# A change to a kernel

A Trainium2 kernel in Tile for eight cores. Each change is traced through the code before it is run; then its result is given, and at the end why.

## The inputs

From the reference program:

~~~python
D_MODEL = 1024
BATCH = 1
SEQ = 512
DEPTH = 1
GRID_W = 64
CTX_LEN = 256
HEAD_DIM = 64
A_HEADS = 4
A_KV_HEADS = 2
A_WIDTH = A_HEADS * HEAD_DIM
A_KV_WIDTH = A_KV_HEADS * HEAD_DIM
HY_WIDTH = 256
HY_ORDER = 2
HY_IN = (HY_ORDER + 1) * HY_WIDTH
HY_BANDS = 16
HY_EMB_DIM = 1 + 2 * HY_BANDS
HY_HIDDEN = 64
HY_FILTER_CH = 2 * HY_ORDER * HY_WIDTH
HY_FAST_DECAY = 0.3
HY_SLOW_DECAY = 1.5
HY_TARGET = 1e-2
D_HEADS = 4
D_VALUE_DIM = 2 * HEAD_DIM
D_WIDTH = D_HEADS * D_VALUE_DIM
D_QK_WIDTH = D_HEADS * 2 * HEAD_DIM
MIX_WIDTH = A_WIDTH + HY_WIDTH + D_WIDTH
IN_SPLITS = (A_WIDTH, A_WIDTH + A_KV_WIDTH, A_WIDTH + 2 * A_KV_WIDTH, A_WIDTH + 2 * A_KV_WIDTH + HY_IN, A_WIDTH + 2 * A_KV_WIDTH + HY_IN + D_QK_WIDTH, A_WIDTH + 2 * A_KV_WIDTH + HY_IN + 2 * D_QK_WIDTH)
IN_WIDTH = A_WIDTH + 2 * A_KV_WIDTH + HY_IN + 2 * D_QK_WIDTH + D_WIDTH
D_FF = 2816
ROPE_THETA = 10000.0
Q_BLOCK = 128
EPS = 1e-6
kernel_name = 'hybrid_parallel_heads_flow_block'
~~~

## The kernel

This version passes the check below. Parts that the changes do not touch are left out, as marked.

~~~python
import math
import ml_dtypes
import numpy as np
import concourse.bass as bass
from concourse import mybir
F32 = mybir.dt.float32
F32R = mybir.dt.float32r
BF16 = mybir.dt.bfloat16
ACT = mybir.ActivationFunctionType
ALU = mybir.AluOpType
AX = mybir.AxisListType
EPS = 1e-6
# ... lines 13 to 25 left out
def _tables():
    t = np.arange(512)
    inv = 10000.0 ** (-np.arange(16, dtype=np.float32) / 16)
    ang = np.concatenate([(t // 64)[:, None] * inv, (t % 64)[:, None] * inv], -1).astype(np.float32)
    rope = np.zeros((128, 2, 72), np.float32)
    for p in range(128):
        f = (p % 64) // 2
        if f < 16:
            rope[p, 0, 0:8], rope[p, 1, 0:8] = np.cos(ang)[::64, f], np.sin(ang)[::64, f]
        else:
            rope[p, 0, 8:], rope[p, 1, 8:] = np.cos(ang)[:64, f], np.sin(ang)[:64, f]
    om = 2 * math.pi * (np.arange(512) + 0.5) / 1024
    th = om[:, None] * (t + 0.5)[None, :]
    dft = np.stack([np.cos(th), np.sin(th)], 1).astype(ml_dtypes.bfloat16)
    ph = (om / 2).reshape(4, 128).T
    rot = np.stack([np.cos(ph), np.sin(ph)], 1).astype(np.float32)
    tt = (t / 511.0).astype(np.float32)
    w = (2.0 * math.pi * t / 512).astype(np.float32)
    bands = np.linspace(1e-4, 15, 16).astype(np.float32)
    z = np.concatenate([tt[None], np.cos(bands[:, None] * w), -np.sin(bands[:, None] * w)], 0).astype(np.float32)
    dl = np.linspace(math.log(1e-2) / 1.5, math.log(1e-2) / 0.3, 256).astype(np.float32)
    decay = np.exp(-tt[:, None] * np.abs(dl)[None]).astype(np.float32)
    ident = np.eye(128, dtype=np.float32)
    L = np.zeros((128, 128), np.float32)
    for i in range(64):
        L[2 * i + 1, 2 * i] = -1.0
        L[2 * i, 2 * i + 1] = 1.0
    bo = np.zeros((128, 128), np.float32)
    bo[:64, :64] = 1
    bo[64:, 64:] = 1
    msk = np.zeros((128, 3, 128), np.float32)
# ... lines 57 to 73 stand in the diff
    kvh = pid // 4
    V, S, G, T, Q = nc.vector, nc.scalar, nc.gpsimd, nc.tensor, nc.sync
    with (
        tc.sbuf_pool(name="sb", bufs=1) as sb,
# ... lines 78 to 83 stand in the diff
        def tl(name, shape, dt=F32, on=None, at=0):
            size = int(np.prod(shape[1:])) * (2 if dt == BF16 else 4)
            size = (size + 31) // 32 * 32
            if on is None:
                off = top[0]
                top[0] += size
                REG[name] = (off, size)
            else:
                off = REG[on][0] + at
                assert at + size <= REG[on][1], (name, on, at, size, REG[on])
                REG[name] = (off, size)
            return sb.tile(shape, dt, name=name, offset=off)
        def tmp(tag, shape, dt=F32, bufs=None):
            nb = {"f512": 4, "k0": 1, "sq": 1, "rk": 1, "jk": 1}.get(tag, bufs)
            return wk.tile(shape, dt, name=tag, tag=tag, **({"bufs": nb} if nb else {}))
        def psw(shape=(128, 1024), dt=F32):
            return pw.tile(list(shape), dt, name="w", tag="w")
        def psb(shape=(128, 512), dt=F32):
# ... lines 102 to 107 stand in the diff
        S.dma_start(out=v1[0:8, :], in_=ins["c"][0].rearrange("(k p) -> k p", p=128))
        S.dma_start(out=v1[8:16, :], in_=ins["c_ctx"][:].rearrange("(k p) -> k p", p=128))
# ... lines 110 to 117 stand in the diff
        win = ins["w_in"][0]
# ... lines 119 to 165 stand in the diff
        V.tensor_copy(onesr[:], onesf[:])
        m4f = tl("m4f", [96, 4], F32)
        V.memset(m4f[:], 0.0)
        V.memset(m4f[0:64, 0:2], 1.0)
# ... lines 170 to 196 stand in the diff
        V.tensor_tensor(sl[:], v1T[:, 0:16], sg[:], op=ALU.mult)
        s4v = s4[:].rearrange("p k (v h) -> p v k h", v=2)
        slv = sl[:].rearrange("p (v k) -> p v k", v=2)
        V.tensor_copy(s4v[:, :, :, 0], slv)
        V.tensor_tensor(s4v[:, :, :, 1], slv, s4v[:, :, :, 0], op=ALU.subtract)
        V.tensor_copy(mine[:, 0:768].rearrange("p (k j) -> p k j", k=8), pxt[:])
        pA = psb([128, 2, 4])
        for b in range(2):
            for k in range(8):
                mm(pA[:, b, :], wmA[:, k, b * 128:(b + 1) * 128], s4[:, k, :], k == 0, k == 7)
        mA = tl("mA", [128, 2, 2])
        V.tensor_reduce(mA[:], pA[:].rearrange("p b (v h) -> p b v h", v=2), axis=AX.X, op=ALU.add)
        V.tensor_tensor(mA[:], mA[:], v1T[:, 24:26].unsqueeze(2).to_broadcast([128, 2, 2]), op=ALU.add)
        EA = tl("EA", [128, 8, 4])
# ... lines 211 to 218 stand in the diff
        lw(96, 128, head * 128 + 1280)
        lw(480, 64, kvh * 64 + 384)
# ... lines 221 to 247 stand in the diff
            Q.dma_start(out=woX[64 + 32 * h:96 + 32 * h, h], in_=wout[256:512, :].rearrange("(k p) n -> p k n", p=32))
        wmB = tl("wmB", [128, 8, 4, 128], BF16)
        for j in range(4):
            Q.dma_start(out=wmB[:, :, j, :], in_=wmod[:, bass.ds(pid * 128 + (2048 + 1024 * j), 128)].rearrange("(k p) n -> p k n", p=128))
# ... lines 252 to 286 stand in the diff
        V.scalar_tensor_tensor(am[:], scv, 1.0, v1T[:, 16:24].unsqueeze(2).to_broadcast([128, 8, 2]), op0=ALU.add, op1=ALU.mult)
        sh4 = tl("sh4", [128, 8, 2, 2], BF16)
        V.tensor_copy(sh4[:, :, :, 0], shv)
        V.tensor_tensor(sh4[:, :, :, 1], shv, sh4[:, :, :, 0], op=ALU.subtract)
        WH = tl("WH", [128, 8, 672], BF16)
        WL = tl("WL", [128, 8, 384], BF16)
        CH = tl("CH", [128, 8, 448], BF16)
# ... lines 294 to 376 stand in the diff
            mm(pss[:, 0:nl], bones[:], sq[:, 0:nl], True, False)
            mm(pss[:, 0:nl], onesr[0:4, :], rel, False, True)
# ... lines 379 to 384 stand in the diff
            t1 = tmp("f512", [128, 512])
            G.tensor_tensor(t1[:, 0:nl], k0f[:, 0:nl], gc, op=ALU.mult)
            t2 = tmp("f512", [128, 512])
            V.tensor_tensor(t2[:, 0:nl], psx[:, 0:nl], sn, op=ALU.mult)
# ... lines 389 to 415 stand in the diff
        for i in range(4):
            mm(pf[:, i, :], h2f[0:65, i * 128:(i + 1) * 128], fw3f[:])
        hf = tl("hf", [128, 4, 4, 32])
# ... lines 419 to 424 stand in the diff
        V.tensor_reduce(hn[:], pn[:].rearrange("p (t d o) -> p o t d", t=4, d=2), axis=AX.XY, op=ALU.add)
        V.tensor_scalar(hn[:], hn[:], EPS, 512.0, op0=ALU.add, op1=ALU.mult)
        V.reciprocal(hn[:], hn[:])
# ... lines 428 to 510 stand in the diff
        S.activation(le[:], ls[:], ACT.Exp)
# ... lines 512 to 530 stand in the diff
                    for f in range(4):
                        mm(q[:, t, :], dft[:, f, a, t * 128:(t + 1) * 128], y[:, a, f, :], a == 0 and f == 0, a == 1 and f == 3)
            V.tensor_tensor(dst, q[:], gate, op=ALU.mult)
        def scores(q, k):
            p = psw()
            mm(p[:, 0:512], q, k[:, 0:512])
            mm(p[:, 512:768], q, k[:, 512:768])
            ng = tmp("ng", [128, 1], bufs=4)
            V.tensor_reduce(ng[:], p[:, 0:768], axis=AX.X, op=ALU.max, negate=True)
            pr = tmp("pr", [128, 768], BF16)
            rsum = tmp("rsum", [128, 1], bufs=4)
            S.activation(pr[:], p[:, 0:768], ACT.Exp, bias=ng[:], accum_out=rsum[:])
            return pr, rsum
        def values(pr, rsum, vcols, nv):
            pt = psb([128, 6, 128], BF16)
# ... lines 546 to 562 left out
        def out_a(t, pr, rsum):
# ... lines 564 to 566 left out
            jk = tmp("jka", [128, 64])
# ... lines 568 to 574 left out
        def out_d1(t, od, pr, rsum):
            po1, rc1 = values(pr, rsum, 64, 128)
            c1 = tmp("c1", [128, 1])
            V.tensor_tensor(c1[:], rc1[:], nlam[:], op=ALU.mult)
            V.scalar_tensor_tensor(od[:], po1[:, 0:128], c1[:], od[:], op0=ALU.mult, op1=ALU.add)
            jk = tmp("jkd", [128, 128])
# ... lines 581 to 620 left out
        EX = tl("EX", [128, 8, 6])
# ... lines 622 to 627 left out
        for t in range(4):
            r0 = 64 + 32 * (t // 2)
            c0 = 256 + 128 * (t % 2)
            T.transpose(pY[r0:r0 + 32, c0:c0 + 128], yhb[:, t, :], ident, tile_position=(0, r0))
        V.tensor_copy(yT[:], pY[:])
        with tc.collective(replica_groups=GROUPS, shared_outs=[EX[:], EY[:]], sems=2) as cc:
            s1, s2 = cc.sems
            i1 = cc.remote_dma_broadcast_einops(EX[:], sx[:], remote_sem=s1, repeat="R p f -> S p R f")
            i2 = cc.remote_dma_broadcast_einops(EY[:], yT[:], remote_sem=s2, repeat="R p f -> S p R f")
            cc.wait_inc(s1, i1, acquire=[EX[:]])
            cc.wait_inc(s2, i2, acquire=[EY[:]])
# ... lines 639 to 670 left out
        xg = tl("xg", [128, 513], BF16, on="WL", at=0)
# ... lines 672 to 678 left out
        ES = tl("ES", [128, 8, 4])
        EH = tl("EH", [128, 8, 513], BF16, on="WH", at=0)
        with tc.collective(replica_groups=GROUPS, shared_outs=[ES[:], EH[:]], sems=2) as cc:
            s1, s2 = cc.sems
            i1 = cc.remote_dma_broadcast_einops(ES[:], s2t[:], remote_sem=s1, repeat="R p f -> S p R f")
            i2 = cc.remote_dma_broadcast_einops(EH[:], xg[:], remote_sem=s2, repeat="R p f -> S p R f")
            cc.wait_inc(s1, i1, acquire=[ES[:]])
            cc.wait_inc(s2, i2, acquire=[EH[:]])
# ... lines 687 to 716 left out
        for b, (c0, n) in enumerate(blk):
# ... lines 718 to 720 left out
            pv = psb()
            for k in range(8):
                mm(pv[0:n, :], wup[:, k, 352 + c0:352 + c0 + n], hh[:, k, :], k == 0, k == 7)
            src, w0, w1, w2, bc = wcol[b]
# ... lines 725 to 741 left out
        ED = tl("ED", [128, 8, 512], BF16, on="WH", at=0)
        with tc.collective(replica_groups=GROUPS, shared_outs=[ED[:]], sems=1) as cc:
            (s1,) = cc.sems
            i1 = cc.remote_dma_broadcast_einops(ED[:], dn[:].rearrange("p s t f -> p s (t f)"), remote_sem=s1, rearrange="R p S f -> S p R f")
            cc.wait_inc(s1, i1, acquire=[ED[:]])
# ... lines 747 to 753 left out
        EO = tl("EO", [128, 4, 8, 128], BF16, on="dft", at=0)
        with tc.collective(replica_groups=GROUPS, shared_outs=[EO[:]], sems=1) as cc:
            (s1,) = cc.sems
            i1 = cc.remote_dma_broadcast_einops(EO[:], fb[:], remote_sem=s1, repeat="R p t f -> S p t R f")
            cc.wait_inc(s1, i1, acquire=[EO[:]])
        Q.dma_start(out=outs[0][0].rearrange("(t p) n -> p t n", p=128), in_=EO[:].rearrange("p t r f -> p t (r f)"))
~~~

## The check

Each version is built for the chip and then run in the instruction-level simulator with its race detector on. The run must end, and the outputs must be finite and agree with the reference within bounds. A version can fail by a data race, a semaphore race, a deadlock, NaN or inf, wrong values, a read of memory that it has not written, or a refusal by the build. The simulator fills memory that was never written with NaN and refuses most reads of bytes that still belong to an earlier tile. Tile gives a tile its slot at its first write; tiles of one tag take their slots in the order in which the code first writes them, while other ready work may be reordered; a deadlock over slots is found when the kernel is built.

## Change 1, to the kernel above

~~~diff
--- before.py
+++ after.py
@@ -57,17 +57,18 @@
     msk[:, 0, :64] = 1
     msk[:, 1, 64:96] = 1
     msk[:, 2, 96:] = 1
-    cst = np.concatenate([ident, L, bo, msk.reshape(128, 384)], 1).astype(ml_dtypes.bfloat16)
-    return rope, dft, rot, z, decay, cst
+    cst = np.concatenate([L, bo, msk.reshape(128, 384)], 1).astype(ml_dtypes.bfloat16)
+    return rope, dft, rot, z, decay, cst, ident.astype(ml_dtypes.bfloat16)
 def kernel(tc, ins, outs):
     nc = tc.nc
-    rope_h, dft_h, rot_h, z_h, decay_h, cst_h = _tables()
+    rope_h, dft_h, rot_h, z_h, decay_h, cst_h, id_h = _tables()
     rope_d = nc.inline_tensor(rope_h, "ropetab")
     dft_d = nc.inline_tensor(dft_h, "dfttab")
     rot_d = nc.inline_tensor(rot_h, "rottab")
     z_d = nc.inline_tensor(z_h, "ztab")
     decay_d = nc.inline_tensor(decay_h, "decaytab")
     cst_d = nc.inline_tensor(cst_h, "csttab")
+    id_d = nc.inline_tensor(id_h, "idtab")
     pid = nc.partition_id()
     half = pid % 2
     head = pid // 2
@@ -78,6 +79,7 @@
         tc.sbuf_pool(name="wk", bufs=2) as wk,
         tc.psum_pool(name="pw", bufs=2) as pw,
         tc.psum_pool(name="pb", bufs=4) as pb,
+        tc.manual_schedule(),
     ):
         REG = {}
         top = [0]
@@ -102,6 +104,9 @@
             return pb.tile(list(shape), dt, name="b", tag="b")
         def mm(o, l, r, st=True, sp=True):
             T.matmul(o, l, r, start=st, stop=sp)
+        ident_t = tl("ident_t", [128, 128], BF16)
+        S.dma_start(out=ident_t[:], in_=id_d[:, :])
+        ident = ident_t[:]
         xt = tl("xt", [96, 1024], BF16)
         Q.dma_start(out=xt[0:64, :], in_=ins["x"][0])
         v1 = tl("v1", [26, 128], BF16)
@@ -110,8 +115,7 @@
         Q.dma_start(out=xt[64:96, :], in_=ins["ctx"][0])
         S.dma_start(out=v1[16:24, :], in_=ins["norm1_g"][0].rearrange("(k p) -> k p", p=128))
         S.dma_start(out=v1[24:26, :], in_=ins["b_mod"][0, bass.ds(pid * 256, 256)].rearrange("(k p) -> k p", p=128))
-        cst = tl("cst", [128, 768], BF16)
-        Q.dma_start(out=cst[:], in_=cst_d[:, :])
+        S.preload_act_table_set("natural_log_exp_and_others")
         wmod = ins["w_mod"][0]
         wmA = tl("wmA", [128, 8, 256], BF16)
         Q.dma_start(out=wmA[:], in_=wmod[:, bass.ds(pid * 256, 256)].rearrange("(k p) n -> p k n", p=128))
@@ -119,47 +123,33 @@
         wi = tl("wi", [128, 8, 672], BF16)
         def lw(c0, n, off):
             Q.dma_start(out=wi[:, :, c0:c0 + n], in_=win[:, bass.ds(off, n)].rearrange("(k p) n -> p k n", p=128))
-        zt = tl("zt", [128, 512], F32)
-        G.dma_start(out=zt[0:33, :], in_=z_d[:, :])
-        fw1b = tl("fw1b", [33, 64], BF16)
-        G.dma_start(out=fw1b[:], in_=ins["hy_fw1"][0])
         v4 = tl("v4", [3, 64], BF16)
         G.dma_start(out=v4[0:1, :], in_=ins["hy_fb1"][:, :])
         G.dma_start(out=v4[1:2, :], in_=ins["hy_fb2"][:, :])
         G.dma_start(out=v4[2:3, :], in_=ins["hy_freq"][:, :])
+        fw1b = tl("fw1b", [33, 64], BF16)
+        G.dma_start(out=fw1b[:], in_=ins["hy_fw1"][0])
+        zt = tl("zt", [128, 512], F32)
+        G.dma_start(out=zt[0:33, :], in_=z_d[:, :])
         fw2b = tl("fw2b", [64, 64], BF16)
         G.dma_start(out=fw2b[:], in_=ins["hy_fw2"][0])
         lw(352, 128, head * 128 + 1792)
         lw(288, 64, kvh * 64 + 256)
         lw(224, 64, head * 64)
+        cst = tl("cst", [128, 640], BF16)
+        masks = cst[:, 256:640].rearrange("p (a b) -> p a b", a=3)
+        Q.dma_start(out=cst[:, 0:256], in_=cst_d[:, 0:256])
         v2 = tl("v2", [24, 128], BF16)
+        rt = tl("rt", [128, 2, 72], F32)
+        Q.dma_start(out=rt[:], in_=rope_d[:, :, :])
         Q.dma_start(out=v2[0:1, :].rearrange("p (a n) -> p a n", a=2), in_=ins["kn_d"][:, :].unsqueeze(1).to_broadcast([1, 2, 64]))
         Q.dma_start(out=v2[1:2, 0:64], in_=ins["qn_a"][:, :])
         Q.dma_start(out=v2[1:2, 64:128], in_=ins["kn_a"][:, :])
         Q.dma_start(out=v2[2:3, :].rearrange("p (a n) -> p a n", a=2), in_=ins["qn_d"][:, :].unsqueeze(1).to_broadcast([1, 2, 64]))
-        Q.dma_start(out=v2[3:4, :], in_=ins["norm2_g"][:, :])
-        Q.dma_start(out=v2[4:8, :], in_=ins["b_mod"][0].rearrange("(j n) -> j n", n=1024)[2:6, bass.ds(pid * 128, 128)])
-        for tap in range(3):
-            Q.dma_start(out=v2[8 + 2 * tap:10 + 2 * tap, :], in_=ins["ffn_conv_w"][0, tap, 0:256].rearrange("(b n) -> b n", b=2))
-        Q.dma_start(out=v2[14:16, :], in_=ins["ffn_conv_b"][0, 0:256].rearrange("(b n) -> b n", b=2))
-        Q.dma_start(out=v2[16:24, :], in_=ins["g_out"][0].rearrange("(b n) -> b n", b=8))
-        rot = tl("rot", [128, 2, 4], F32)
-        Q.dma_start(out=rot[:], in_=rot_d[:, :, :])
-        rt = tl("rt", [128, 2, 72], F32)
-        Q.dma_start(out=rt[:], in_=rope_d[:, :, :])
-        fw3b = tl("fw3b", [65, 4, 32], BF16)
-        Q.dma_start(out=fw3b[0:64], in_=ins["hy_fw3"][0].rearrange("k (g c) -> k g c", g=4)[:, :, bass.ds(pid * 32, 32)])
-        Q.dma_start(out=fw3b[64:65], in_=ins["hy_fb3"][:, :].rearrange("k (g c) -> k g c", g=4)[:, :, bass.ds(pid * 32, 32)])
-        dec = tl("dec", [128, 4, 32], F32)
-        Q.dma_start(out=dec[:], in_=decay_d[:, bass.ds(pid * 32, 32)].rearrange("(k p) c -> p k c", p=128))
+        epst = tl("epst", [128, 1], F32)
+        V.memset(epst[:], EPS)
         one1 = tl("one1", [128, 1], F32)
         V.memset(one1[:], 1.0)
-        warm = tl("warm", [128, 1], F32)
-        S.activation(warm[:], one1[:], ACT.Ln)
-        epst = tl("epst", [128, 1], F32)
-        V.memset(epst[:], EPS)
-        ident = cst[:, 0:128]
-        masks = cst[:, 384:768].rearrange("p (a b) -> p a b", a=3)
         onesf = tl("onesf", [128, 128], F32)
         V.memset(onesf[:], 1.0)
         onesr = tl("onesr", [128, 128], F32R)
@@ -170,27 +160,34 @@
         V.memset(m4f[64:96, 2:4], 1.0)
         m4 = tl("m4", [96, 4], F32R)
         V.tensor_copy(m4[:], m4f[:])
+        mine = tl("mine", [128, 770], BF16)
+        V.memset(mine[96:128, 768:770], 0.0)
+        identf = tl("identf", [128, 128], F32)
+        V.tensor_copy(identf[:], ident)
+        identf = identf[:]
+        h1 = tl("h1", [128, 512])
+        h2f = tl("h2f", [128, 512])
+        G.memset(h2f[64:65, :], 1.0)
+        woX = tl("woX", [128, 2, 8, 128], BF16)
+        u0 = tl("u0", [96, 514])
+        V.memset(u0[:, 0:1], 0.0)
+        V.memset(u0[:, 513:514], 0.0)
         def vec_t(src, r, w, name):
             p = psb([128, 128], BF16)
             T.transpose(p[0:w, 0:r], src, ident[0:r, 0:r])
             o = tl(name, [w, r], F32)
             V.tensor_copy(o[:], p[0:w, 0:r])
             return o
-        mine = tl("mine", [128, 770], BF16)
-        V.memset(mine[96:128, 768:770], 0.0)
         XC = tl("XC", [128, 8, 768], BF16)
+        v1T = vec_t(v1[:], 26, 128, "v1T")
+        sg = tl("sg", [128, 16])
+        S.activation(sg[:], v1T[:, 0:16], ACT.Exp, scale=-1.0)
         jk = tl("jk0", [96, 1024], BF16, on="XC", at=0)
         S.activation(jk[:], xt[:], ACT.Square, accum_out=mine[0:96, 768:770].bitcast(F32))
-        v1T = vec_t(v1[:], 26, 128, "v1T")
         pxt = psb([128, 8, 96], BF16)
         for k in range(8):
             T.transpose(pxt[:, k, :], xt[:, k * 128:(k + 1) * 128], ident[0:96, 0:96])
-        identf = tl("identf", [128, 128], F32)
-        V.tensor_copy(identf[:], ident)
-        identf = identf[:]
         s4 = tl("s4", [128, 8, 4], BF16)
-        sg = tl("sg", [128, 16])
-        S.activation(sg[:], v1T[:, 0:16], ACT.Exp, scale=-1.0)
         V.tensor_scalar(sg[:], sg[:], 1.0, None, op0=ALU.add)
         V.reciprocal(sg[:], sg[:])
         sl = tl("sl", [128, 16])
@@ -211,8 +208,8 @@
         XG = tl("XG", [128, 8, 770], BF16)
         with tc.collective(replica_groups=GROUPS, shared_outs=[EA[:], XG[:]], sems=2) as cc:
             s1, s2 = cc.sems
+            i1 = cc.remote_dma_broadcast_einops(EA[:], mA[:].rearrange("p a b -> p (a b)"), remote_sem=s1, repeat="R p f -> S p R f")
             i2 = cc.remote_dma_broadcast_einops(XG[:], mine[:], remote_sem=s2, repeat="R p f -> S p R f")
-            i1 = cc.remote_dma_broadcast_einops(EA[:], mA[:].rearrange("p a b -> p (a b)"), remote_sem=s1, repeat="R p f -> S p R f")
             cc.wait_inc(s1, i1, acquire=[EA[:]])
             cc.wait_inc(s2, i2, acquire=[XG[:]])
         V.memset(wi[0:1, 0, 96:97], 0.0)
@@ -221,27 +218,40 @@
         lw(544, 128, head * 128 + 2304)
         for j in range(3):
             lw(32 * j, 32, pid * 32 + (512 + 256 * j))
-        dft = tl("dft", [128, 4, 2, 512], BF16)
-        Q.dma_start(out=dft[:], in_=dft_d[:, :, :].rearrange("(k p) a f -> p k a f", p=128))
+        fw3b = tl("fw3b", [65, 4, 32], BF16)
+        Q.dma_start(out=fw3b[0:64], in_=ins["hy_fw3"][0].rearrange("k (g c) -> k g c", g=4)[:, :, bass.ds(pid * 32, 32)])
+        Q.dma_start(out=fw3b[64:65], in_=ins["hy_fb3"][:, :].rearrange("k (g c) -> k g c", g=4)[:, :, bass.ds(pid * 32, 32)])
+        dec = tl("dec", [128, 4, 32], F32)
+        Q.dma_start(out=dec[:], in_=decay_d[:, bass.ds(pid * 32, 32)].rearrange("(k p) c -> p k c", p=128))
+        rot = tl("rot", [128, 2, 4], F32)
+        Q.dma_start(out=rot[:], in_=rot_d[:, :, :])
+        Q.dma_start(out=v2[3:4, :], in_=ins["norm2_g"][:, :])
+        Q.dma_start(out=v2[4:8, :], in_=ins["b_mod"][0].rearrange("(j n) -> j n", n=1024)[2:6, bass.ds(pid * 128, 128)])
+        for tap in range(3):
+            Q.dma_start(out=v2[8 + 2 * tap:10 + 2 * tap, :], in_=ins["ffn_conv_w"][0, tap, 0:256].rearrange("(b n) -> b n", b=2))
+        Q.dma_start(out=v2[14:16, :], in_=ins["ffn_conv_b"][0, 0:256].rearrange("(b n) -> b n", b=2))
+        Q.dma_start(out=v2[16:24, :], in_=ins["g_out"][0].rearrange("(b n) -> b n", b=8))
         v3 = tl("v3", [8, 96], BF16)
         Q.dma_start(out=v3[0:3, :].rearrange("t (g c) -> t g c", g=3), in_=ins["hy_conv_w"][0].rearrange("t (g c) -> t g c", g=3)[:, :, bass.ds(pid * 32, 32)])
         Q.dma_start(out=v3[3:4, :].rearrange("t (g c) -> t g c", g=3), in_=ins["hy_conv_b"][:, :].rearrange("t (g c) -> t g c", g=3)[:, :, bass.ds(pid * 32, 32)])
+        dft = tl("dft", [128, 4, 2, 512], BF16)
+        Q.dma_start(out=dft[:], in_=dft_d[:, :, :].rearrange("(k p) a f -> p k a f", p=128))
         Q.dma_start(out=v3[4:7, :], in_=ins["ffn_conv_w"][0, :, 256:352])
         Q.dma_start(out=v3[7:8, :], in_=ins["ffn_conv_b"][:, 256:352])
+        hbias = tl("hbias", [128, 2, 32], BF16)
+        Q.dma_start(out=hbias[:], in_=ins["hy_bias"][0:1].to_broadcast([128, 2, 32]))
+        Q.dma_start(out=cst[:, 256:640], in_=cst_d[:, 256:640])
+        lamv = tl("lamv", [128, 4, 64], BF16)
+        for j, n in enumerate(("lam_q1", "lam_k1", "lam_q2", "lam_k2")):
+            Q.dma_start(out=lamv[:, j, :], in_=ins[n][0:1, :].to_broadcast([128, 64]))
         v5 = tl("v5", [8, 128], BF16)
         for h in range(2):
             Q.dma_start(out=v5[:].rearrange("(a g) n -> a g n", g=2)[:, h, 0:64], in_=ins["g_out"][0, 0:256].rearrange("(b n) -> b n", b=4))
         for h in range(2):
             Q.dma_start(out=v5[:, 64 + 32 * h:96 + 32 * h], in_=ins["g_out"][0, 256:512].rearrange("(b n) -> b n", b=8))
-        lamv = tl("lamv", [128, 4, 64], BF16)
-        for j, n in enumerate(("lam_q1", "lam_k1", "lam_q2", "lam_k2")):
-            Q.dma_start(out=lamv[:, j, :], in_=ins[n][0:1, :].to_broadcast([128, 64]))
-        hbias = tl("hbias", [128, 2, 32], BF16)
-        Q.dma_start(out=hbias[:], in_=ins["hy_bias"][0:1].to_broadcast([128, 2, 32]))
         wout = ins["w_out"][0]
         woD = tl("woD", [128, 4, 128], BF16)
         Q.dma_start(out=woD[:], in_=wout[512:1024, :].rearrange("(k p) n -> p k n", p=128))
-        woX = tl("woX", [128, 2, 8, 128], BF16)
         G.memset(woX[:], 0.0)
         for h in range(2):
             Q.dma_start(out=woX[0:64, h].rearrange("p (a g) n -> p a g n", g=2)[:, :, h, :], in_=wout[0:256, :].rearrange("(k p) n -> p k n", p=64))
@@ -252,35 +262,43 @@
         wup = tl("wup", [128, 8, 704], BF16)
         for j in range(2):
             Q.dma_start(out=wup[:, :, j * 352:(j + 1) * 352], in_=ins["w_up"][0][:, bass.ds(pid * 352 + 2816 * j, 352)].rearrange("(k p) n -> p k n", p=128))
-        wdn = tl("wdn", [128, 3, 1024], BF16)
-        Q.dma_start(out=wdn[:, 0:2, :], in_=ins["w_down"][0, 0:256, :].rearrange("(k p) n -> p k n", p=128))
-        Q.dma_start(out=wdn[0:96, 2, :], in_=ins["w_down"][0, 256:352, :])
-        v4T = vec_t(v4[:], 3, 64, "v4T")
         fw1f = tl("fw1f", [33, 64])
         V.tensor_copy(fw1f[:], fw1b[:])
         fw2f = tl("fw2f", [64, 64])
         V.tensor_copy(fw2f[:], fw2b[:])
+        v4T = vec_t(v4[:], 3, 64, "v4T")
         frq = tl("frq", [64, 1])
         V.tensor_scalar(frq[:], v4T[:, 2:3], 1.0 / (2 * math.pi), None, op0=ALU.mult)
-        h1 = tl("h1", [128, 512])
-        h2f = tl("h2f", [128, 512])
-        V.memset(h2f[64:65, :], 1.0)
-        def sine(dst, ps, bias):
+        def sine(dst, ps, bias, E):
             u = tmp("f512", [128, 512])
             u = u[0:64]
             V.tensor_scalar(u[:], ps, bias, frq[:], op0=ALU.add, op1=ALU.mult)
             n = tmp("f512", [128, 512])
             n = n[0:64]
-            V.tensor_scalar(n[:], u[:], 12582912.0, None, op0=ALU.add)
-            V.tensor_scalar(n[:], n[:], 12582912.0, None, op0=ALU.subtract)
-            V.tensor_tensor(u[:], u[:], n[:], op=ALU.subtract)
-            S.activation(dst, u[:], ACT.Sin, scale=6.2831850)
+            E.tensor_scalar(n[:], u[:], 12582912.0, None, op0=ALU.add)
+            E.tensor_scalar(n[:], n[:], 12582912.0, None, op0=ALU.subtract)
+            E.tensor_tensor(u[:], u[:], n[:], op=ALU.subtract)
+            return lambda: S.activation(dst, u[:], ACT.Sin, scale=6.2831850)
         p = psb()
         mm(p[0:64, :], fw1f[:], zt[0:33, :])
-        sine(h1[0:64, :], p[0:64, :], v4T[:, 0:1])
-        p = psb()
-        mm(p[0:64, :], fw2f[:], h1[0:64, :])
-        sine(h2f[0:64, :], p[0:64, :], v4T[:, 1:2])
+        sine(h1[0:64, :], p[0:64, :], v4T[:, 0:1], V)()
+        p_mlp2 = psb()
+        mm(p_mlp2[0:64, :], fw2f[:], h1[0:64, :])
+        v2Ta = vec_t(v2[0:3, :], 3, 128, "v2Ta")
+        V.tensor_scalar(v2Ta[0:64, 1:2], v2Ta[0:64, 1:2], 0.125, None, op0=ALU.mult)
+        V.tensor_scalar(v2Ta[:, 2:3], v2Ta[:, 2:3], 0.125, None, op0=ALU.mult)
+        bones = tl("bones", [128, 128], F32R)
+        gcos, Lg = [], []
+        def table(name, src):
+            o = tl(name, [128, 512])
+            ov = o[:].rearrange("p (r c) -> p r c", r=8)
+            G.tensor_tensor(ov, src[:, 0:8].unsqueeze(2).to_broadcast([128, 8, 64]), src[:, 8:72].unsqueeze(1).to_broadcast([128, 8, 64]), op=ALU.add)
+            return o
+        sint = table("sint", rt[:, 1, :])
+        for j in range(3):
+            g = tl("rtg%d" % j, [128, 72])
+            V.tensor_scalar(g[:], rt[:, 0, :], v2Ta[:, j:j + 1], None, op0=ALU.mult)
+            gcos.append(table("gcos%d" % j, g))
         shv = EA[:, 0:4, :].rearrange("p r (b v) -> p (r b) v", v=2)
         scv = EA[:, 4:8, :].rearrange("p r (b v) -> p (r b) v", v=2)
         am = tl("am", [128, 8, 2])
@@ -294,83 +312,68 @@
         CL = tl("CL", [128, 8, 256], BF16)
         for k in range(8):
             w = wi[:, k, 224:480]
+            S.activation(WH[:, k, 224:480], w, ACT.Copy, scale=am[:, k, 0:1])
             S.activation(CH[:, k, 0:256], w, ACT.Copy, scale=am[:, k, 1:2])
-            V.tensor_scalar(WH[:, k, 224:480], w, am[:, k, 0:1], None, op0=ALU.mult)
             V.scalar_tensor_tensor(WL[:, k, 128:384], w, am[:, k, 0:1], WH[:, k, 224:480], op0=ALU.mult, op1=ALU.subtract)
             V.scalar_tensor_tensor(CL[:, k, :], w, am[:, k, 1:2], CH[:, k, 0:256], op0=ALU.mult, op1=ALU.subtract)
+            if k == 2:
+                sin2 = sine(h2f[0:64, :], p_mlp2[0:64, :], v4T[:, 1:2], G)
+        sin2()
+        S.preload_act_table_set("natural_log_exp_and_others")
+        xg = XG[:, :, 0:768].rearrange("p r (k t) -> p r k t", k=8)
+        lat = lambda k: xg[:, :, k, 0:64]
+        ctx = lambda k: xg[:, :, k, 64:96]
         lnr = tl("lnr", [96, 8])
         S.activation(lnr[:], XG[0:96, :, 768:770].bitcast(F32).rearrange("p r o -> p (r o)"), ACT.Ln, scale=1.0 / 1024, bias=epst[0:96])
         rr = tl("rr", [96, 2, 8])
+        S.activation(rr[:, 1], lnr[:], ACT.Exp, scale=0.5)
         S.activation(rr[:, 0], lnr[:], ACT.Exp, scale=-0.5)
-        S.activation(rr[:, 1], lnr[:], ACT.Exp, scale=0.5)
-        rdg = tl("rdg", [96, 2, 8, 96], F32R, on="XC", at=2048)
-        for j in range(2):
+        rdg = tl("rdg", [96, 2, 8, 96], F32R)
+        for j in (1, 0):
             G.tensor_tensor(rdg[:, j], identf[0:96, 0:96].unsqueeze(1).to_broadcast([96, 8, 96]), rr[:, j].unsqueeze(2).to_broadcast([96, 8, 96]), op=ALU.mult)
-        rb = tl("rb", [128, 768])
-        ri = tl("ri", [4, 768], F32R)
-        for j, (lhs, dst, m) in enumerate(((onesr[0:96, :], rb, 128), (m4[:], ri, 4))):
-            p = psw([128, 2, 512])
-            for b in range(2):
-                mm(p[0:m, b, 0:384], lhs, rdg[:, j, 4 * b:4 * b + 4, :].rearrange("p r t -> p (r t)"))
-            pv = p[0:m, :, 0:384].rearrange("p b (q t) -> p b q t", t=96)
-            S.activation(dst[:, 0:512].rearrange("p (b q t) -> p b q t", b=2, q=4), pv[:, :, :, 0:64], ACT.Copy)
-            S.activation(dst[:, 512:768].rearrange("p (b q t) -> p b q t", b=2, q=4), pv[:, :, :, 64:96], ACT.Copy)
-        re = tl("re", [4, 768], F32R)
-        S.activation(re[:], ri[:].bitcast(F32), ACT.Square, scale=math.sqrt(32 * EPS))
-        pr6 = psb([128, 6])
-        for i in range(6):
-            mm(pr6[:, i:i + 1], rb[0:1, i * 128:(i + 1) * 128], one1[0:1, :])
-        r6 = tl("r6", [128, 6])
-        V.tensor_copy(r6[:], pr6[:])
+            if j:
+                G.tensor_copy(XC[:, :, 512:768].rearrange("p k (r t) -> p r k t", r=8), xg[:, :, :, 64:96])
         for k in range(8):
-            S.activation(WH[:, k, 0:224], wi[:, k, 0:224], ACT.Copy, scale=am[:, k, 0:1])
+            S.activation(CH[:, k, 256:448], wi[:, k, 480:672], ACT.Copy, scale=am[:, k, 1:2])
+        for k in range(8):
+            V.tensor_scalar(WH[:, k, 96:224], wi[:, k, 96:224], am[:, k, 0:1], None, op0=ALU.mult)
             V.scalar_tensor_tensor(WL[:, k, 0:128], wi[:, k, 96:224], am[:, k, 0:1], WH[:, k, 96:224], op0=ALU.mult, op1=ALU.subtract)
-            G.tensor_scalar(WH[:, k, 480:672], wi[:, k, 480:672], am[:, k, 0:1], None, op0=ALU.mult)
-            G.tensor_scalar(CH[:, k, 256:448], wi[:, k, 480:672], am[:, k, 1:2], None, op0=ALU.mult)
-        v2T = vec_t(v2[:], 24, 128, "v2T")
-        V.tensor_scalar(v2T[0:64, 1:2], v2T[0:64, 1:2], 0.125, None, op0=ALU.mult)
-        V.tensor_scalar(v2T[:, 2:3], v2T[:, 2:3], 0.125, None, op0=ALU.mult)
-        bones = tl("bones", [128, 128], F32R)
-        V.tensor_copy(bones[:], cst[:, 256:384])
-        def table(name, src):
-            o = tl(name, [128, 512])
-            ov = o[:].rearrange("p (r c) -> p r c", r=8)
-            G.tensor_tensor(ov, src[:, 0:8].unsqueeze(2).to_broadcast([128, 8, 64]), src[:, 8:72].unsqueeze(1).to_broadcast([128, 8, 64]), op=ALU.add)
-            return o
-        sint = table("sint", rt[:, 1, :])
-        gcos, Lg = [], []
         for j in range(3):
             lg = tl("Lg%d" % j, [128, 128], F32R)
-            V.tensor_scalar(lg[:], cst[:, 128:256], v2T[:, j:j + 1], None, op0=ALU.mult)
+            V.tensor_scalar(lg[:], cst[:, 0:128], v2Ta[:, j:j + 1], None, op0=ALU.mult)
             Lg.append(lg)
-            g = tl("rtg%d" % j, [128, 72])
-            V.tensor_scalar(g[:], rt[:, 0, :], v2T[:, j:j + 1], None, op0=ALU.mult)
-            gcos.append(table("gcos%d" % j, g))
-        xg = XG[:, :, 0:768].rearrange("p r (k t) -> p r k t", k=8)
-        pb0 = psw([128, 2, 512])
-        for k in range(8):
-            mm(pb0[0:4, 0, 0:256], sh4[:, k].rearrange("p v h -> p (v h)"), wi[:, k, 224:480], k == 0, k == 7)
+        V.tensor_copy(bones[:], cst[:, 128:256])
         brow = tl("brow", [4, 672], F32R)
-        S.activation(brow[:, 224:480], pb0[0:4, 0, 0:256], ACT.Copy)
-        def proj(p, c0, n, lat, ctx, ril, ric):
-            for k in range(8):
+        ri = tl("ri", [4, 768], F32R)
+        rb = tl("rb", [128, 768])
+        b2T, qT, kT = tl("b2T", [128, 768], F32R), tl("qT", [128, 256], F32R), tl("kT", [128, 768], F32R)
+        def proj(p, c0, n, lat, ctx, ks, last=None):
+            for k in ks:
                 mm(p[:, 0:n], WH[:, k, c0:c0 + 128], lat(k), k == 0, False)
                 mm(p[:, 0:n], WL[:, k, c0 - 96:c0 + 32], lat(k), False, False)
                 if ctx:
                     mm(p[:, 512:768], CH[:, k, c0 - 224:c0 - 96], ctx(k), k == 0, False)
                     mm(p[:, 512:768], CL[:, k, c0 - 224:c0 - 96], ctx(k), False, False)
-            mm(p[:, 0:n], brow[:, c0:c0 + 128], ril, False, True)
-            if ctx:
-                mm(p[:, 512:768], brow[:, c0:c0 + 128], ric, False, True)
-        b2T, qT, kT = tl("b2T", [128, 768], F32R), tl("qT", [128, 256], F32R), tl("kT", [128, 768], F32R)
-        def evac(p, n, tag):
+            if last is not None:
+                mm(p[:, 0:n], brow[:, c0:c0 + 128], last, False, True)
+                if ctx:
+                    mm(p[:, 512:768], brow[:, c0:c0 + 128], ri[:, 512:768], False, True)
+        def unmix(dst, p, m, copy):
+            pv = p[0:m].rearrange("p (b q) t -> p b q t", b=2)
+            for d0, d1, t0, t1 in ((0, 512, 0, 64), (512, 768, 64, 96)):
+                copy(dst[:, d0:d1].rearrange("p (b q t) -> p b q t", b=2, q=4), pv[:, :, :, t0:t1])
+        def bias_rows(c0, n):
+            p = psb()
+            for k in range(8):
+                mm(p[0:4, 0:n], sh4[:, k].rearrange("p v h -> p (v h)"), wi[:, k, c0:c0 + n], k == 0, k == 7)
+            V.tensor_copy(brow[:, c0:c0 + n], p[0:4, 0:n])
+        def evac(p, n):
             k0 = tmp("k0", [128, 768], F32R)
             V.tensor_copy(k0[:, 0:n], p[:, 0:n])
             sq = tmp("sq", [128, 768], F32R)
             S.activation(sq[:, 0:n], p[:, 0:n], ACT.Square)
             return k0, sq
-        def normrope(j, k0, sq, n, nl, rel, rec, gc, sn, dst):
-            k0f = k0[:].bitcast(F32)
+        def norm_pe(j, k0, sq, n, nl, rel, rec):
             psx = psb()
             mm(psx[:, 0:nl], Lg[j][:], k0[:, 0:nl])
             pss = psw()
@@ -379,6 +382,9 @@
             if n > nl:
                 mm(pss[:, nl:n], bones[:], sq[:, nl:n], True, False)
                 mm(pss[:, nl:n], onesr[0:4, :], rec, False, True)
+            return psx, pss
+        def norm_ew(j, k0, psx, pss, n, nl, gc, sn, dst):
+            k0f = k0[:].bitcast(F32)
             rk = tmp("rk", [128, 768])
             S.activation(rk[:, 0:n], pss[:, 0:n], ACT.Ln, scale=1.0 / 64)
             S.activation(rk[:, 0:n], rk[:, 0:n], ACT.Exp, scale=-0.5)
@@ -389,27 +395,80 @@
             V.tensor_tensor(t2[:, 0:nl], t2[:, 0:nl], t1[:, 0:nl], op=ALU.add)
             V.tensor_tensor(dst[:, 0:nl], t2[:, 0:nl], rk[:, 0:nl], op=ALU.mult)
             if n > nl:
-                V.scalar_tensor_tensor(dst[:, nl:n], k0f[:, nl:n], v2T[:, j:j + 1], rk[:, nl:n], op0=ALU.mult, op1=ALU.mult)
-        lat = lambda k: xg[:, :, k, 0:64]
-        ctx = lambda k: xg[:, :, k, 64:96]
-        pk = psw()
-        proj(pk, 352, 512, lat, ctx, ri[:, 0:512], ri[:, 512:768])
-        e0 = evac(pk, 768, 0)
-        pk = psw()
-        proj(pk, 224, 512, lat, ctx, ri[:, 0:512], ri[:, 512:768])
-        e1 = evac(pk, 768, 1)
-        normrope(0, *e0, 768, 512, re[:, 0:512], re[:, 512:768], gcos[0][:], sint[:], kT)
-        pb1 = psw([128, 2, 512])
-        for b, (c0, n) in enumerate(((0, 224), (480, 192))):
+                V.scalar_tensor_tensor(dst[:, nl:n], k0f[:, nl:n], v2Ta[:, j:j + 1], rk[:, nl:n], op0=ALU.mult, op1=ALU.mult)
+        p0, p1 = psw(), psw()
+        proj(p0, 352, 512, lat, ctx, range(0, 8))
+        bias_rows(224, 256)
+        proj(p1, 224, 512, lat, ctx, range(0, 5))
+        for (c0, c1, r0) in ((0, 512, 0), (512, 768, 4)):
+            pass
+        prr = [psb([128, 4, 96]), psb([128, 4, 96])]
+        for b in range(2):
+            mm(prr[b][0:4], m4[:], rdg[:, 1, 4 * b:4 * b + 4, :].rearrange("p r t -> p (r t)"))
+            for d0, t0, nt in ((0, 0, 64), (512, 64, 32)):
+                V.tensor_copy(ri[:, d0 + 4 * nt * b:d0 + 4 * nt * (b + 1)].rearrange("p (q t) -> p q t", q=4), prr[b][0:4, :, t0:t0 + nt])
+        re = tl("re", [4, 768], F32R)
+        S.activation(re[:], ri[:].bitcast(F32), ACT.Square, scale=math.sqrt(32 * EPS))
+        proj(p1, 224, 512, lat, ctx, range(5, 6))
+        proj(p0, 352, 512, lat, ctx, (), ri[:, 0:512])
+        e0 = evac(p0, 768)
+        proj(p1, 224, 512, lat, ctx, range(6, 8), ri[:, 0:512])
+        bias_rows(0, 224)
+        pq = psb()
+        qlat = lambda k: xg[:, bass.ds(half * 4, 4), k, 0:64]
+        hq = bass.ds(half * 256, 256)
+        proj(pq, 96, 256, qlat, None, range(0, 6))
+        n0 = norm_pe(0, *e0, 768, 512, re[:, 0:512], re[:, 512:768])
+        for k in range(8):
+            V.tensor_scalar(WH[:, k, 480:672], wi[:, k, 480:672], am[:, k, 0:1], None, op0=ALU.mult)
+        e1 = evac(p1, 768)
+        V.tensor_copy(XC[:, :, 0:512].rearrange("p k (r t) -> p r k t", r=8), xg[:, :, :, 0:64])
+        norm_ew(0, e0[0], *n0, 768, 512, gcos[0][:], sint[:], kT)
+        proj(pq, 96, 256, qlat, None, range(6, 8), ri[:, hq])
+        for b in range(2):
+            pr = psb([128, 4, 96])
+            mm(pr[:], onesr[0:96, :], rdg[:, 0, 4 * b:4 * b + 4, :].rearrange("p r t -> p (r t)"))
+            for d0, t0, nt in ((0, 0, 64), (512, 64, 32)):
+                S.activation(rb[:, d0 + 4 * nt * b:d0 + 4 * nt * (b + 1)].rearrange("p (q t) -> p q t", q=4), pr[:, :, t0:t0 + nt], ACT.Copy)
+        n1 = norm_pe(1, *e1, 768, 512, re[:, 0:512], re[:, 512:768])
+        e2 = evac(pq, 256)
+        norm_ew(1, e1[0], *n1, 768, 512, gcos[1][:], sint[:], b2T)
+        qaT = tl("qaT", [128, 256], F32R)
+        G.tensor_copy(qaT[64:128, :], b2T[0:64, hq].bitcast(F32))
+        bias_rows(480, 192)
+        pr6 = psb([128, 6])
+        for i in range(6):
+            mm(pr6[:, i:i + 1], rb[0:1, i * 128:(i + 1) * 128], one1[0:1, :])
+        r6 = tl("r6", [128, 6])
+        V.tensor_copy(r6[:], pr6[:])
+        vt = tl("vt", [128, 6, 192], BF16)
+        def vproj(i):
+            p = psb()
             for k in range(8):
-                mm(pb1[0:4, b, 0:n], sh4[:, k].rearrange("p v h -> p (v h)"), wi[:, k, c0:c0 + n], k == 0, k == 7)
-            S.activation(brow[:, c0:c0 + n], pb1[0:4, b, 0:n], ACT.Copy)
-        pq = psb()
-        proj(pq, 96, 256, lambda k: xg[:, bass.ds(half * 4, 4), k, 0:64], None, ri[:, bass.ds(half * 256, 256)], None)
-        e2 = evac(pq, 256, 2)
-        normrope(1, *e1, 768, 512, re[:, 0:512], re[:, 512:768], gcos[1][:], sint[:], b2T)
-        qaT = tl("qaT", [128, 256], F32R)
-        V.tensor_copy(qaT[64:128, :], b2T[0:64, bass.ds(half * 256, 256)].bitcast(F32))
+                mm(p[:, 0:192], XC[:, k, i * 128:(i + 1) * 128], WH[:, k, 480:672] if i < 4 else CH[:, k, 256:448], k == 0, False)
+            mm(p[:, 0:192], ri[:, i * 128:(i + 1) * 128], brow[:, 480:672], False, True)
+            S.activation(vt[:, i, :], p[:, 0:192], ACT.Copy, scale=r6[:, i:i + 1])
+        vproj(0)
+        n2 = norm_pe(2, *e2, 256, 256, re[:, hq], None)
+        norm_ew(2, e2[0], *n2, 256, 256, gcos[2][:, hq], sint[:, hq], qT)
+        for k in range(8):
+            V.tensor_scalar(WH[:, k, 0:96], wi[:, k, 0:96], am[:, k, 0:1], None, op0=ALU.mult)
+        for i in range(1, 6):
+            vproj(i)
+        wdn = tl("wdn", [128, 3, 1024], BF16, on="rdg")
+        Q.dma_start(out=wdn[:, 0:2, :], in_=ins["w_down"][0, 0:256, :].rearrange("(k p) n -> p k n", p=128))
+        Q.dma_start(out=wdn[0:96, 2, :], in_=ins["w_down"][0, 256:352, :])
+        v3T = vec_t(v3[:], 8, 96, "v3T")
+        ph = psb()
+        for k in range(8):
+            mm(ph[0:96, :], WH[:, k, 0:96], lat(k), k == 0, False)
+        mm(ph[0:96, :], brow[:, 0:96], ri[:, 0:512], False, True)
+        V.tensor_tensor(u0[:, 1:513], ph[0:96, :], rb[0:96, 0:512], op=ALU.mult)
+        u1 = tl("u1", [96, 512], on="zt")
+        S.activation(u1[:], u0[:, 1:513], ACT.Identity, scale=v3T[:, 1:2], bias=v3T[:, 3:4])
+        V.scalar_tensor_tensor(u1[:], u0[:, 0:512], v3T[:, 0:1], u1[:], op0=ALU.mult, op1=ALU.add)
+        ub = tl("ub", [96, 512], BF16)
+        V.scalar_tensor_tensor(ub[:], u0[:, 2:514], v3T[:, 2:3], u1[:], op0=ALU.mult, op1=ALU.add)
         fw3f = tl("fw3f", [65, 128])
         V.tensor_copy(fw3f[:], fw3b[:].rearrange("k g c -> k (g c)"))
         pf = psb([128, 4, 128])
@@ -419,6 +478,11 @@
         V.tensor_tensor(hf[:], pf[:].rearrange("p t (g c) -> p t g c", g=4), dec[:].unsqueeze(2).to_broadcast([128, 4, 4, 32]), op=ALU.mult)
         ha = tl("ha", [128, 512], F32R)
         S.activation(ha[:], hf[:].rearrange("p t g c -> p (t g c)"), ACT.Abs)
+        put = psb([128, 4, 96], BF16)
+        for i in range(4):
+            T.transpose(put[:, i, :], ub[:, i * 128:(i + 1) * 128], ident[0:96, 0:96])
+        ut = tl("ut", [128, 4, 96], BF16)
+        V.tensor_copy(ut[:], put[:])
         pn = psb()
         mm(pn[:], onesr[:], ha[:])
         hn = tl("hn", [128, 64])
@@ -428,83 +492,33 @@
         V.memset(hf[0:1, 0, 2:4, :], 0.0)
         hpm = tl("hpm", [128, 4, 2, 64], BF16)
         hfv = hf[:].rearrange("p t (d o) c -> p t d (o c)", d=2)
-        G.tensor_tensor(hpm[:, :, 0, :], hfv[:, :, 0, :], hfv[:, :, 1, :], op=ALU.add)
-        G.tensor_tensor(hpm[:, :, 1, :], hfv[:, :, 0, :], hfv[:, :, 1, :], op=ALU.subtract)
-        vt = tl("vt", [128, 6, 192], BF16)
-        V.tensor_copy(XC[:, :, 0:512].rearrange("p k (r t) -> p r k t", r=8), xg[:, :, :, 0:64])
-        G.tensor_copy(XC[:, :, 512:768].rearrange("p k (r t) -> p r k t", r=8), xg[:, :, :, 64:96])
-        for i in range(6):
-            p = psb()
-            for k in range(8):
-                mm(p[:, 0:192], XC[:, k, i * 128:(i + 1) * 128], WH[:, k, 480:672] if i < 4 else CH[:, k, 256:448], k == 0, False)
-            mm(p[:, 0:192], ri[:, i * 128:(i + 1) * 128], brow[:, 480:672], False, True)
-            if i % 2:
-                S.activation(vt[:, i, :], p[:, 0:192], ACT.Copy, scale=r6[:, i:i + 1])
-            else:
-                V.tensor_scalar(vt[:, i, :], p[:, 0:192], r6[:, i:i + 1], None, op0=ALU.mult)
-        normrope(2, *e2, 256, 256, re[:, bass.ds(half * 256, 256)], None, gcos[2][:, bass.ds(half * 256, 256)], sint[:, bass.ds(half * 256, 256)], qT)
+        V.tensor_tensor(hpm[:, :, 0, :], hfv[:, :, 0, :], hfv[:, :, 1, :], op=ALU.add)
+        V.tensor_tensor(hpm[:, :, 1, :], hfv[:, :, 0, :], hfv[:, :, 1, :], op=ALU.subtract)
+        hb5 = tl("hb5", [128, 64])
+        G.tensor_scalar(hb5[:], hbias[:].rearrange("p a b -> p (a b)"), 1.0 / 512, None, op0=ALU.mult)
+        rotn = tl("rotn", [128, 2, 4, 64], on="h1")
+        G.tensor_tensor(rotn[:], rot[:].unsqueeze(3).to_broadcast([128, 2, 4, 64]), hn[:].unsqueeze(1).unsqueeze(1).to_broadcast([128, 2, 4, 64]), op=ALU.mult)
         kc = []
         for a in range(2):
             p = psb([128, 4, 128])
             for f in range(4):
                 for k in range(4):
                     mm(p[:, f, :], dft[:, k, a, f * 128:(f + 1) * 128], hpm[:, k, :, :].rearrange("p a b -> p (a b)"), k == 0, k == 3)
-            o = tl("kc%d" % a, [128, 4, 2, 64], on=("hf", "h1")[a])
-            S.activation(o[:].rearrange("p f a b -> p f (a b)"), p[:], ACT.Copy)
-            kc.append(o)
+            kc.append(p)
         Kr = tl("Kr", [128, 4, 64])
         Ki = tl("Ki", [128, 4, 64])
         ka = tl("ka", [128, 4, 64], on="h2f", at=0)
         kb = tl("kb", [128, 4, 64], on="h2f", at=1024)
-        G.tensor_tensor(Kr[:], kc[0][:, :, 0, :], rot[:, 0].unsqueeze(2).to_broadcast([128, 4, 64]), op=ALU.mult)
-        G.tensor_tensor(ka[:], kc[1][:, :, 0, :], rot[:, 1].unsqueeze(2).to_broadcast([128, 4, 64]), op=ALU.mult)
+        V.tensor_tensor(Kr[:], kc[0][:, :, 0:64], rotn[:, 0], op=ALU.mult)
+        V.tensor_tensor(Ki[:], kc[0][:, :, 64:128], rotn[:, 1], op=ALU.mult)
+        V.tensor_tensor(ka[:], kc[1][:, :, 0:64], rotn[:, 1], op=ALU.mult)
+        V.tensor_tensor(kb[:], kc[1][:, :, 64:128], rotn[:, 0], op=ALU.mult)
         G.tensor_tensor(Kr[:], Kr[:], ka[:], op=ALU.add)
-        G.tensor_tensor(Ki[:], kc[0][:, :, 1, :], rot[:, 1].unsqueeze(2).to_broadcast([128, 4, 64]), op=ALU.mult)
-        G.tensor_tensor(kb[:], kc[1][:, :, 1, :], rot[:, 0].unsqueeze(2).to_broadcast([128, 4, 64]), op=ALU.mult)
+        G.tensor_tensor(Kr[:], Kr[:], hb5[:].unsqueeze(1).to_broadcast([128, 4, 64]), op=ALU.add)
         G.tensor_tensor(Ki[:], Ki[:], kb[:], op=ALU.subtract)
-        hnb = hn[:].unsqueeze(1).to_broadcast([128, 4, 64])
-        G.tensor_tensor(Kr[:], Kr[:], hnb, op=ALU.mult)
-        G.tensor_tensor(Ki[:], Ki[:], hnb, op=ALU.mult)
-        hb5 = tl("hb5", [128, 64])
-        G.tensor_scalar(hb5[:], hbias[:].rearrange("p a b -> p (a b)"), 1.0 / 512, None, op0=ALU.mult)
-        G.tensor_tensor(Kr[:], Kr[:], hb5[:].unsqueeze(1).to_broadcast([128, 4, 64]), op=ALU.add)
-        KR, KI = [], []
-        for o in range(2):
-            a = tl("KR%d" % o, [128, 2, 4, 32])
-            b = tl("KI%d" % o, [128, 2, 4, 32])
-            G.tensor_copy(a[:, 0], Kr[:, :, o * 32:(o + 1) * 32])
-            G.tensor_copy(a[:, 1], Kr[:, :, o * 32:(o + 1) * 32])
-            G.tensor_copy(b[:, 0], Ki[:, :, o * 32:(o + 1) * 32])
-            G.tensor_scalar(b[:, 1], Ki[:, :, o * 32:(o + 1) * 32], -1.0, None, op0=ALU.mult)
-            KR.append(a)
-            KI.append(b)
-        v3T = vec_t(v3[:], 8, 96, "v3T")
-        ph = psb()
-        for k in range(8):
-            mm(ph[0:96, :], WH[:, k, 0:96], lat(k), k == 0, False)
-        mm(ph[0:96, :], brow[:, 0:96], ri[:, 0:512], False, True)
-        u0 = tl("u0", [96, 514])
-        V.memset(u0[:, 0:1], 0.0)
-        V.memset(u0[:, 513:514], 0.0)
-        V.tensor_tensor(u0[:, 1:513], ph[0:96, :], rb[0:96, 0:512], op=ALU.mult)
-        u1 = tl("u1", [96, 512], on="zt")
-        S.activation(u1[:], u0[:, 1:513], ACT.Identity, scale=v3T[:, 1:2], bias=v3T[:, 3:4])
-        V.scalar_tensor_tensor(u1[:], u0[:, 0:512], v3T[:, 0:1], u1[:], op0=ALU.mult, op1=ALU.add)
-        ub = tl("ub", [96, 512], BF16)
-        V.scalar_tensor_tensor(ub[:], u0[:, 2:514], v3T[:, 2:3], u1[:], op0=ALU.mult, op1=ALU.add)
-        put = psb([128, 4, 96], BF16)
-        for i in range(4):
-            T.transpose(put[:, i, :], ub[:, i * 128:(i + 1) * 128], ident[0:96, 0:96])
-        ut = tl("ut", [128, 4, 96], BF16)
-        V.tensor_copy(ut[:], put[:])
-        v5T = vec_t(v5[:], 8, 128, "v5T")
-        G.tensor_tensor(woD[:], woD[:], v2T[:, 20:24].unsqueeze(2).to_broadcast([128, 4, 128]), op=ALU.mult)
-        G.tensor_scalar(woD[:], woD[:], 0.8, None, op0=ALU.mult)
-        for h in range(2):
-            G.tensor_tensor(woX[:, h], woX[:, h], v5T[:].unsqueeze(2).to_broadcast([128, 8, 128]), op=ALU.mult)
         lq = tl("lq", [128, 2, 64])
         lv = lamv[:].rearrange("p (a b) n -> p a b n", a=2)
-        V.tensor_tensor(lq[:], lv[:, :, 0, :], lv[:, :, 1, :], op=ALU.mult)
+        G.tensor_tensor(lq[:], lv[:, :, 0, :], lv[:, :, 1, :], op=ALU.mult)
         ls = tl("ls", [128, 2])
         V.tensor_reduce(ls[:], lq[:], axis=AX.X, op=ALU.add)
         le = tl("le", [128, 2])
@@ -512,19 +526,26 @@
         nlam = tl("nlam", [128, 1])
         V.tensor_tensor(nlam[:], le[:, 1:2], le[:, 0:1], op=ALU.subtract)
         V.tensor_scalar(nlam[:], nlam[:], -0.2, None, op0=ALU.add)
+        v2T = vec_t(v2[:], 24, 128, "v2T")
+        v5T = vec_t(v5[:], 8, 128, "v5T")
+        V.tensor_scalar(v2T[:, 20:24], v2T[:, 20:24], 0.8, None, op0=ALU.mult)
+        G.tensor_tensor(woD[:], woD[:], v2T[:, 20:24].unsqueeze(2).to_broadcast([128, 4, 128]), op=ALU.mult)
+        for h in range(2):
+            G.tensor_tensor(woX[:, h], woX[:, h], v5T[:].unsqueeze(2).to_broadcast([128, 8, 128]), op=ALU.mult)
         def fftconv(o, src, gate, dst):
             p = psb([128, 2, 4, 32])
             for a in range(2):
                 for f in range(4):
                     for k in range(4):
                         mm(p[:, a, f, :], dft[:, k, a, f * 128:(f + 1) * 128], src[:, k, :], k == 0, k == 3)
+            k0, k1 = o * 32, (o + 1) * 32
             y1 = tmp("y1", [128, 2, 4, 32])
-            V.tensor_tensor(y1[:], p[:], KR[o][:], op=ALU.mult)
+            V.tensor_tensor(y1[:], p[:], Kr[:, :, k0:k1].unsqueeze(1).to_broadcast([128, 2, 4, 32]), op=ALU.mult)
             y2 = tmp("y2", [128, 2, 4, 32])
-            V.tensor_tensor(y2[:, 0], p[:, 1], KI[o][:, 0], op=ALU.mult)
-            V.tensor_tensor(y2[:, 1], p[:, 0], KI[o][:, 1], op=ALU.mult)
+            V.tensor_tensor(y2[:], p[:], Ki[:, :, k0:k1].unsqueeze(1).to_broadcast([128, 2, 4, 32]), op=ALU.mult)
             y = tmp("yy", [128, 2, 4, 32], BF16)
-            V.tensor_tensor(y[:], y1[:], y2[:], op=ALU.add)
+            V.tensor_tensor(y[:, 0], y1[:, 0], y2[:, 1], op=ALU.add)
+            V.tensor_tensor(y[:, 1], y1[:, 1], y2[:, 0], op=ALU.subtract)
             q = psb([128, 4, 32])
             for t in range(4):
                 for a in range(2):
~~~

### Trace

**Step 1. The hunks in order.**
- Tables: `ident` leaves `cst_h` for its own `idtab`; `cst` narrows from 768 to 640 columns.
- Context: `tc.manual_schedule()` is entered beside the pools `wk` (bufs=2), `pw` (2), `pb` (4).
- Loads: `ident_t` is loaded first; `zt`, `fw1b`, `rt`, `rot`, `fw3b`, `dec`, the lower rows of `v2`, the masks and `dft` move.
- Setup: `mine`, `identf`, `h1`, `h2f`, `woX`, `u0` move up; `warm` becomes a table preload.
- First collective: the two sends swap.
- `sine` takes an engine and returns its final activation as a lambda; `p_mlp2` (tag `b`) stays live longer.
- `v2Ta`, the rope tables and `gcos` move up.
- `rdg` gets its own bytes; `XC` is filled in two places.
- `normrope` splits into `norm_pe` (psum tags `b`, `w`) and `norm_ew` (tags `rk`, `f512`); `proj` takes ranges of k.
- The order of `evac`, `norm_pe`, `norm_ew` is new. `vproj`, `wdn` on `rdg`, `u0` and `ub` move.
- `kc` stays in PSUM; `rotn` lies on `h1`; `KR`/`KI` go; `fftconv` reads `Kr`/`Ki`.

**Step 2. Identity and masks.** Does every slice of `cst` still name the right table? `L` is now columns 0:128, `bo` 128:256, masks 256:640. `lg` reads `cst[:, 0:128]`, `bones` reads `cst[:, 128:256]`, and the masks come through `cst_d[:, 256:640]`. The offsets agree, and `ident = ident_t[:]` stands before its first reader in `vec_t`.

**Step 3. Partial `v2`.** `v2Ta` transposes `v2[0:3, :]` after DMAs for rows 0, 1 (both halves) and 2 are written. The later full `v2T` follows the DMAs to rows 3 to 23. The six-row gap in time does not matter, because `v2T[:, 20:24]` is used only after the full transpose. The 0.8 is now applied to that vector once, ahead of `woD`.

**Step 4. Aliases.** `rdg` is 2·8·96·4 = 6144 bytes per partition, and `wdn` is 3·1024·2 = 6144, so `on="rdg"` fits. The last `rdg` reads, `mm(pr[:], onesr[0:96, :], rdg[:, 0, ...])`, precede the `wdn` DMA. `rotn` is 2·4·64·4 = 2048 bytes, exactly `h1`, whose reader `mm(p_mlp2[0:64, :], fw2f[:], h1[0:64, :])` is long past. The four `KR`/`KI` tiles, 1024 bytes each, disappear. No space concern arises.

**Step 5. Operands.** `E` is `G` for the second sine. Its three instructions touch only `u` and `n`, SBUF tiles; the read of PSUM, `V.tensor_scalar(u[:], ps, ...)`, stays on V. The products that now read `kc[a]` from PSUM moved from G to V, each with one PSUM input. `hfv`, `hn` and `rot` are SBUF. The Trainium skill's PSUM page bars GpSimd from PSUM, and no changed G line names a PSUM tile.

**Step 6. `f512` slots.** There are four slots. First sine: u, n. Second: u, n, held until `sin2()`. `sin2()` is written before the first `norm_ew`, so t1, t2 of the first take the two slots of sine one, and later pairs the next two. Nothing waits backwards here.

**Step 7. `w` slots.** `p0` and `p1` take both. `norm_pe(0)` asks for `pss`, the third tile. `e0 = evac(p0, 768)` is written earlier and reads `p0` on V and S, so `p0` can be given back. The `pss` of `norm_pe(1)` needs `p1`, read by `e1`. The demand is met provided `e1` can run.

**Step 8. `k0` slots.** Can `e1` run? The unchanged helper holds `{"f512": 4, "k0": 1, "sq": 1, "rk": 1, "jk": 1}`, so tag `k0` has one slot. In `evac`, `k0 = tmp("k0", [128, 768], F32R)` is first written by `V.tensor_copy(k0[:, 0:n], p[:, 0:n])`. The written order is now:
1. `e0 = evac(p0, 768)`: V writes tile k0 number 0 into the only slot.
2. `n0 = norm_pe(0, *e0, ...)`: PE reads it through `Lg[j][:], k0[:, 0:nl]`.
3. `e1 = evac(p1, 768)`: V writes k0 number 1, which needs that same slot.
4. `norm_ew(0, e0[0], *n0, ...)`: G reads number 0 in `G.tensor_tensor(t1[:, 0:nl], k0f[:, 0:nl], gc, ...)`, and V reads it in `V.scalar_tensor_tensor(dst[:, nl:n], k0f[:, nl:n], ...)`, with n = 768 > nl = 512.

Number 0 is released only when all its readers are done, one of them a V instruction behind number 1's V write. In the earlier text `e1 = evac(pk, 768, 1)` also stood before `normrope(0, ...)`, but there the scheduler could move the ready reads ahead of the blocked copy. The change enters `tc.manual_schedule()`; by its name, and by the hand-interleaved order of this body, V issues in written order. The copy then waits for the release, the release waits for the V read at item 4, and that read sits behind the copy. This closes a cycle on V itself.

**Step 9. Does the pattern repeat, and does `sq` share it?** `e2 = evac(pq, 256)` asks for the slot while `e1[0]` is still to be read by `norm_ew(1, e1[0], ...)`, so the same cycle occurs a second time. `sq` escapes: its sole reader is PE in `norm_pe`, which is written before the next `evac`. `rk` is both written and read inside one `norm_ew`.

**Step 10. `b` slots, briefly.** `pq` lives from `proj(pq, ..., range(0, 6))` to `e2`, while `psx` of n0, two `pr` and `psx` of n1 are asked for. The n0 `psx` and the `pr` tiles have readers written earlier, so only e2's `k0` wait blocks there.

**Step 11. Other new pieces.** In `fftconv`, y[0] = p0·Kr + p1·Ki and y[1] = p1·Kr − p0·Ki, which matches the removed `KI[:, 1]` with factor −1. `proj` keeps start only at k == 0 and stop only on the `brow` term, in banks of its own for columns 0:512 and 512:768. The swapped sends keep s1 with `EA` and s2 with `XG`.

**Step 12. Weighing.** The arithmetic and aliases hold. The one-slot `k0` tag against the order evac, norm_pe, evac, norm_ew under a fixed order is met on every schedule and at build, before any run. The remaining doubt is whether `manual_schedule` still allows reordering on V, which the printed lines do not settle. The forecast is a slot deadlock reported when the kernel is built.

Verdict before the run: it deadlocks (chance of passing: 8 in 100).

### Result

The version deadlocked.

~~~text
concourse.bass_interp.DeadlockException: Deadlock detected!
Tile k0_556 (needed by I-557, InstTensorCopy from kernel.py::372) is waiting for a slot of tag 'k0' (without tag= or offset=, a tile's tag is its name) of pool 'wk' (bufs=1); all of that tag's slots are held by k0_504.
If the tiles on a line above must be live at the same time, raise bufs= for their tag or give some of them another tag.
Core 0, ins I-559, InstActivation from kernel.py::374 deadlocked waiting for instruction I-557, InstTensorCopy from kernel.py::372 to complete in instruction I-559
Core 0, ins I-560, InstTensorCopy from kernel.py::425 deadlocked waiting for instruction I-557, InstTensorCopy from kernel.py::372 to start in instruction I-560
Core 0, ins I-562, InstActivation from kernel.py::389 deadlocked waiting for instruction I-559, InstActivation from kernel.py::374 to start in instruction I-562
Core 0, ins I-563, InstActivation from kernel.py::390 deadlocked waiting for instruction I-562, InstActivation from kernel.py::389 to complete in instruction I-563
Core 0, ins I-567, InstTensorTensor from kernel.py::394 deadlocked waiting for instruction I-560, InstTensorCopy from kernel.py::425 to start in instruction I-567
Core 0, ins I-568, InstTensorTensor from kernel.py::395 deadlocked waiting for instruction I-567, InstTensorTensor from kernel.py::394 to complete in instruction I-568
Core 0, ins I-569, InstTensorTensor from kernel.py::396 deadlocked waiting for instruction I-568, InstTensorTensor from kernel.py::395 to complete in instruction I-569
Core 0, ins I-569, InstTensorTensor from kernel.py::396 deadlocked waiting for instruction I-563, InstActivation from kernel.py::390 to complete in instruction I-569
Core 0, ins I-570, InstTensorScalarPtr from kernel.py::398 deadlocked waiting for instruction I-563, InstActivation from kernel.py::390 to complete in instruction I-570
Core 0, ins I-570, InstTensorScalarPtr from kernel.py::398 deadloc
~~~

## Trying a fix

Step 8 found this: k0_504 is tile number 0, k0_556 number 1, I-557 the `V.tensor_copy` of `e1`, and I-567 to I-570 fall in `norm_ew(0, ...)`. A second slot keeps the interleaving and also covers the `e2` repeat of step 9.

~~~diff
--- before.py
+++ after.py
@@ -97,5 +97,5 @@
             return sb.tile(shape, dt, name=name, offset=off)
         def tmp(tag, shape, dt=F32, bufs=None):
-            nb = {"f512": 4, "k0": 1, "sq": 1, "rk": 1, "jk": 1}.get(tag, bufs)
+            nb = {"f512": 4, "k0": 2, "sq": 1, "rk": 1, "jk": 1}.get(tag, bufs)
             return wk.tile(shape, dt, name=tag, tag=tag, **({"bufs": nb} if nb else {}))
         def psw(shape=(128, 1024), dt=F32):
~~~

With two slots `e1` needs no release, and `e2` waits only for readers in `norm_ew(0, ...)`, written earlier. The slot costs 3072 bytes per partition, while dropping `KR`/`KI` freed 4096 and the other tile changes cancel. The printed `b`, `w`, `sq`, `rk` and `f512` requests wait on earlier-written readers. The risk is a slot cycle or ordering fault hidden in the left-out attention code under the manual order. Chance of passing: 77 in 100.

The patched version passed the check.

The run confirms that two `k0` slots let the version pass; it was not run on a chip. The patch cures the fault and keeps the interleaving, for 3072 bytes per partition; writing `norm_ew(0, ...)` before `e1` would give some of that up. "`e1` needs no release" holds for `k0` alone, as its `sq` tile waits for a PE read. "waits only for readers in `norm_ew(0, ...)`" omits the PE read in `norm_pe(0, ...)`.

## Why change 1 failed

The rule comes from the message and the code: with `tc.manual_schedule()` each engine keeps written order, so no read that frees a slot may wait, on its own engine or through another, for the write that claims the slot. Here the last V read of k0_504 is written behind V's own claim. It is also held through S: I-570 waits for I-563, that for I-562, that for I-559, and that for I-557. The old kernel also wrote `e1` before `normrope(0, ...)` with one slot; without that context, ready reads could be scheduled ahead of the copy.

On a chip. The build stops while the instructions are being ordered, so no program exists and nothing reaches a chip.

The trace in hindsight. Step 8 decided it. Its reading of `tc.manual_schedule()` rested on the name and on the hand-interleaved order; the message settles it, and with it step 12's doubt, because I-560 waits for I-557 to start.

Step 2 is false: "its first reader in `vec_t`"; the first reader is `V.tensor_copy(identf[:], ident)`, written before `vec_t`, and `ident` stands before that too, so nothing turns on it.

Step 3 is false: "six-row gap"; rows 3 to 23 are 21 rows.

Step 6 is false: "u, n, held until `sin2()`"; only u is, since the subtraction is n's last reader.

Step 10 is false: "only e2's `k0` wait blocks there"; the reader of n0's `psx` is in `norm_ew(0)` on V, I-567, stuck behind `e1`'s copy.

Step 9's second cycle at `e2` follows from the text but was not run separately; the patched version lacks it, having two slots.

To carry over. When a kernel is put under a fixed issue order and its stages are interleaved, check for each write that claims a taken slot that none of the reads that free it waits for that write, either by standing behind it on the same engine or through a chain of waits over other engines. Otherwise give the tag another slot or write the reads earlier.
